# Multi-layer hybrid attention with product-key expert rows, convolution and gated mixing

A Trainium2 kernel in raw Bass, and a series of changes to it. Each change is traced through the code, then its result is given.

The kernel runs five engine programs that are ordered only by counted semaphores. SP streams weight units through a four-slot `ring`, the PE turns them into numbered chunks in `psP`, and ScalarE empties each chunk, with `proj_ready` and `chunk_taken` counting in both directions. Between the first attention section and the two later layers, VectorE picks 128 expert rows per token, and Pool gathers them into the seven slots of `rowbuf`. For each of the 256 gathers, which bring one row per partition, VectorE takes a dot product with `xs`, ScalarE applies Gelu and scales the result by the routing weight in `pidx[2]`, and VectorE adds the weighted value half to `x_sb`. `row_summed` hands each slot back to Pool, and `peer_added` starts the later layers.

## The inputs

The reference program's inputs, by name, type and shape:

~~~text
x: float32 [1, 256, 2048]
positions: int32 [1, 256]
mix_norm_g: float32 [1, 2048]
w_in: float32 [1, 2048, 11344]
b_forget: float32 [1, 16]
b_gate: float32 [1, 4096]
mla_q_latent_g: float32 [1, 512]
w_q_up: float32 [1, 512, 3072]
mla_kv_latent_g: float32 [1, 512]
w_kv_up: float32 [1, 512, 4096]
mla_q_norm_g: float32 [1, 192]
mla_k_norm_g: float32 [1, 192]
fox_q_norm_g: float32 [1, 128]
fox_k_norm_g: float32 [1, 128]
w_out: float32 [1, 4096, 2048]
ffn_norm_g: float32 [1, 2048]
w_peer_q: float32 [1, 2048, 2048]
peer_sub_keys: float32 [1, 8, 2, 128, 128]
peer_u: float32 [1, 16384, 2048]
peer_v: float32 [1, 16384, 2048]
w_in_2: float32 [2, 2048, 7680]
diff_lambda_2: float32 [2, 4, 64]
diff_head_gain_2: float32 [2, 128]
conv_dw_2: float32 [2, 31, 512]
conv_b_2: float32 [2, 512]
conv_ln_g_2: float32 [2, 512]
conv_ln_b_2: float32 [2, 512]
conv_pw_2: float32 [2, 512, 512]
w_out_2: float32 [2, 2048, 2048]
ln_g_2: float32 [2, 2048]
ln_b_2: float32 [2, 2048]
rel_bias_2: float32 [32, 12]
~~~

## The kernel

This version passes the check below. Parts that the changes do not touch are left out, as marked.

~~~python
import math
from contextlib import ExitStack
import numpy as np
import concourse.bass as bass
from concourse import mybir
F32 = mybir.dt.float32
U32 = mybir.dt.uint32
I32 = mybir.dt.int32
ALU = mybir.AluOpType
ACT = mybir.ActivationFunctionType
AX = mybir.AxisListType.X
P = 128
S = 256
TT = S // P
D = 2048
DC = D // P
HG = 4
ROPE = 64
LAT = 512
LC = LAT // P
UNIT = 2048
RING = 4
NEG = -1.0e30
PH = 8
TOPK = 16
NK = 128
LAYERS2 = 2
ALPHA = (2 * LAYERS2) ** 0.25
TAPS = 31
CC = 4
CONV_UNITS = 76
SLOTS = PH * TOPK
GBUFS = 7
COLS = [("mix_g", 16), ("ffn_g", 16), ("b_gate", 32), ("qlat_g", 4), ("kvlat_g", 4), ("mq_g", 1), ("mk_g", 1),
        ("fq_g", 1), ("fk_g", 1), ("b_forget", 1), ("conv_w", 2 * CC * TAPS), ("conv_b", 2 * CC),
        ("cln_g", 2 * CC), ("cln_b", 2 * CC), ("head_g", 2)]
COL = {}
NCOLS = 0
# ... lines 39 to 41 left out
KONST = [("ident", P), ("iota", P), ("ones", P), ("eps6", 1), ("eps5", 1), ("lsc128", 1), ("lsc192", 1), ("one", 1)]
KOL = {}
NKONST = 0
for _name, _n in KONST:
    KOL[_name] = NKONST
    NKONST += _n
GROUPS = (["fox"] * 4 + ["mla"] * 4) + (["diff"] + ["dil"] * 2) * LAYERS2
N1 = 8
PARTS = {"fox": ["q", "k", "v"], "mla": ["q", "r", "k", "v"], "diff": ["q", "k", "v"], "dil": ["q", "k", "v"]}
C_CQ, C_CKV, C_SMALL, C_GATE = 0, 1, 2, 3
CHUNK = {}
_c = C_GATE + 8
for _g in range(N1):
    for _p in PARTS[GROUPS[_g]]:
        CHUNK[(_g, _p)] = _c
        _c += 1
C_OUT1 = _c
C_PQ = C_OUT1 + 4
_c = C_PQ + 4
C_L2 = []
C_PW = []
C_OUT2 = []
for _l in range(LAYERS2):
    C_L2.append(_c)
    _c += 6
    for _g in range(N1 + 3 * _l, N1 + 3 * _l + 3):
        for _p in PARTS[GROUPS[_g]]:
            CHUNK[(_g, _p)] = _c
            _c += 1
    C_PW.append(_c)
    C_OUT2.append(_c + 1)
    _c += 5
U_LAT, U_GATE, U_FOX = 0, 8, 40
U_MLA = U_FOX + 48
U_OUT1 = U_MLA + 16
U_PQ = U_OUT1 + 32
U_L2 = [U_PQ + 16 + CONV_UNITS * _l for _l in range(LAYERS2)]
N_UNITS = U_L2[-1] + CONV_UNITS
def before(seq, n):
    return sum(seq[:n])
def rope_before(n):
    return before([2 if k == "mla" else 1 for k in GROUPS], n)
def pass_before(n):
    return before([2 if k == "diff" else 1 for k in GROUPS], n)
def diff_before(n):
    return before([1 if k == "diff" else 0 for k in GROUPS], n)
class Count:
    def __init__(self, eng, sem):
        self.eng, self.sem, self.n, self.off = eng, sem, 0, 0
    def add(self, ins):
        ins.then_inc(self.sem, 1)
        self.n += 1
    def own(self, back=0):
        self.eng.wait_ge(self.sem, self.off + (self.n - back))
    def link(self, ins):
        self.add(ins)
        self.own()
    def enter(self, i, per):
        self.n0, self.per, self.off = self.n, per, i * per
    def leave(self, trips):
        assert self.n - self.n0 == self.per, (self.n - self.n0, self.per)
        self.n, self.off = self.n0 + self.per * trips, 0
def build(nc, a, out):
    with ExitStack() as ctx:
        def sb(name, shape, dt=F32):
            return ctx.enter_context(nc.sbuf_tensor(name, shape, dt))
        def sem(name):
            return ctx.enter_context(nc.semaphore(name))
        x_sb = sb("x_sb", [P, TT, D])
        hT = sb("hT", [P, DC, S])
        ring = sb("ring", [P, RING, UNIT])
        big = sb("big", [P, 128 * S])
        cols = sb("cols", [P, NCOLS])
        kst = sb("kst", [P, NKONST])
        small = sb("small", [P, 640])
        aux = sb("aux", [P, 2048])
        psA = ctx.enter_context(nc.psum_tensor("psA", [P, 4, 512], F32))
        psP = ctx.enter_context(nc.psum_tensor("psP", [P, 4, 512], F32))
        f_scratch = nc.dram_tensor("f_scratch", (16, S), F32, kind="Internal")
        b_scratch = nc.dram_tensor("b_scratch", (12, 384), F32, kind="Internal")
# ... lines 122 to 124 left out
        def kc(name, p=P):
            return kst[0:p, KOL[name]:KOL[name] + 1]
        def col(name, i=0):
            return cols[:, COL[name] + i:COL[name] + i + 1]
        def v3(ap, b):
            return ap.rearrange("p (a b) -> p a b", b=b)
        def v4(ap, b, c):
            return ap.rearrange("p (a b c) -> p a b c", b=b, c=c)
        def rep(ap, n):
            return ap.unsqueeze(len(ap.shape)).to_broadcast(list(ap.shape) + [n])
        def over(ap, n):
            return ap.unsqueeze(1).to_broadcast([ap.shape[0], n] + list(ap.shape[1:]))
        at = [0]
        def take(n):
            at[0] += n
            return small[:, at[0] - n:at[0]]
# ... lines 141 to 161 left out
        def bg(start, n):
            return big[:, start:start + n]
# ... lines 164 to 175 left out
        cqT, ckvT = v3(bg(30720, 1024), S), v3(bg(31744, 1024), S)
        xs = v3(bg(16384, 4096), D)
        wsmall = v3(bg(25088, 1280), 80)
        lat = [v3(q_raw[0], LAT), v3(q_raw[1], LAT)]
        fz, fabs, flog, FT = (big[0:16, 22016 + S * i:22016 + S * (i + 1)] for i in range(4))
        ropt = aux[:, 768:1280]
        mask384 = aux[:, 0:384]
        rq_g, rk_g, freq = aux[:, 384:448], aux[:, 448:512], aux[:, 512:544]
        rarg = aux[:, 544:544 + 128]
        rk_i = aux[:, 672:672 + 64]
        convh = v3(bg(4096, CC * (S + TAPS - 1)), S + TAPS - 1)
        cacc = v3(bg(5240, 1024), S)
# ... lines 188 to 193 left out
        ln_g, ln_b = bg(8192, D), bg(10240, D)
        buck, lnc, brow = big[0:32, 22016:22400], big[0:12, 22400:22784], big[0:12, 22784:23168]
        relb = big[0:32, 23168:23180]
        flip = bg(23552, P)
        hank = v3(bg(18944, 12 * S), S)
        dlam = aux[:, 0:256]
        dprod = aux[:, 256:384]
        skT = v3(bg(0, 2048), NK)
        pqT = [v3(bg(2048, 1024), S), v3(bg(3072, 1024), S)]
        sc = [v3(bg(24576, 1024), NK), v3(bg(25600, 1024), NK)]
        vals, idxu, idxf = bg(26624, 512), bg(27136, 512).bitcast(U32), bg(27648, 512)
        cand, eq = bg(28160, 2048), bg(30208, 2048)
        posu, posh = bg(32256, 128).bitcast(U32), bg(32384, 128).bitcast(U32)
        posx, topv, tope = bg(32512, 128), bg(32640, 128), aux[:, 1536:1664]
        pidx = [aux[:, 256 * i:256 * (i + 1)] for i in range(3)]
        eid = [aux[:, 768 + SLOTS * t:768 + SLOTS * (t + 1)].bitcast(U32) for t in range(TT)]
        dots = aux[:, 1024:1280]
        gelus = aux[:, 1280:1536]
        grow = bg(20480, D)
        rowbuf = [bg(o, 2 * D) for o in (4096, 8192, 12288, 20480, 0, 24576, 28672)]
        arrived = [sem(f"unit_arrived{i}") for i in range(RING)]
        unit_used = sem("unit_used")
        x_in, in_in = sem("x_in"), sem("in_in")
        proj_ready, chunk_taken = sem("proj_ready"), sem("chunk_taken")
        act_own, dve_own, pool_own = sem("act_own"), sem("dve_own"), sem("pool_own")
        xs_ready, xt_done, xt_act, xt_dve = sem("xs_ready"), sem("xt_done"), sem("xt_act"), sem("xt_dve")
        rope_arg, rope_sin = sem("rope_arg"), sem("rope_sin")
        f_abs, f_log, f_cum, f_back = sem("f_abs"), sem("f_log"), sem("f_cum"), sem("f_back")
        lat_rs, lat_scaled, latT_done, latT_ready = sem("lat_rs"), sem("lat_scaled"), sem("latT_done"), sem("latT_ready")
        fqT_done, fq_ready = sem("fqT_done"), sem("fq_ready")
        ss_ready, rs_ready, qk_ready = sem("ss_ready"), sem("rs_ready"), sem("qk_ready")
        t1_done, qT_ready, kT_ready = sem("t1_done"), sem("qT_ready"), sem("kT_ready")
        s_done, shifted, exp_done, p_ready = sem("s_done"), sem("shifted"), sem("exp_done"), sem("p_ready")
        pT_done, PT_ready, y_done, y_taken = sem("pT_done"), sem("PT_ready"), sem("y_done"), sem("y_taken")
        x_added = sem("x_added")
        sk_in, sc_done, sc_taken = sem("sk_in"), sem("sc_done"), sem("sc_taken")
        top_sub, top_exp, topk_done = sem("top_sub"), sem("top_exp"), sem("topk_done")
        row_in = [sem(f"row_in{b}") for b in range(GBUFS)]
        grow_in, ids_ready, dot_done = sem("grow_in"), sem("ids_ready"), sem("dot_done")
        gelu_done, row_summed, peer_added = sem("gelu_done"), sem("row_summed"), sem("peer_added")
        b_in, b_row_done, b_row, b_out, hank_in, flip_done, flip_taken = (
            sem(n) for n in ("b_in", "b_row_done", "b_row", "b_out", "hank_in", "flip_done", "flip_taken"))
        h_pad, h_ready, conv_done, pw_in = (sem(n) for n in ("h_pad", "h_ready", "conv_done", "pw_in"))
        lam_dot, lam_exp = sem("lam_dot"), sem("lam_exp")
        ysq_ready, y_copied, yss_done, yrs_ready = sem("ysq_ready"), sem("y_copied"), sem("yss_done"), sem("yrs_ready")
        cm_done, cc_ready, csq_ready, cv_done, crs_ready, cn_ready, conv_act, merged_all = (
            sem(n) for n in ("cm_done", "cc_ready", "csq_ready", "cv_done", "crs_ready", "cn_ready",
                             "conv_act", "merged_all"))
        lnrow_in, ln_mean, ln_rs, x_norm, out_sem = (
            sem(n) for n in ("lnrow_in", "ln_mean", "ln_rs", "x_norm", "out_sem"))
        psA_q = psA[:, 0:2, :].rearrange("p b (h s) -> p (b h) s", s=S)
        psA_k = psA[:, 2:4, :].rearrange("p b (h s) -> p (b h) s", s=S)
        block = ctx.enter_context(nc.Block())
        def pairN(c):
            return psP[:, 2 * (c % 2):2 * (c % 2) + 2, :]
        def pairT(c):
            return pairN(c).rearrange("p b (h s) -> p (b h) s", s=S)
        def f0(n):
            return {"fox": 16 + 4 * n, "mla": 4 * (n - 4), "diff": 0, "dil": 4 * ((n - N1) % 3)}[GROUPS[n]]
        def slots(lo, hi):
            for g in range(lo, hi + 1):
                yield (g if g < hi else None), (g - 1 if g > lo else None)
        sections = [(0, N1)] + [(N1 + 3 * l, N1 + 3 * l + 3) for l in range(LAYERS2)]
        @block.sync
        def _(sp):
            def load(u, s, src, i=0, per=0):
                if u >= RING:
                    sp.wait_ge(unit_used, i * per + (u - RING + 1))
                n = src.shape[2] * src.shape[1]
                sp.dma_start(ring[:, s, 0:n].rearrange("p (k n) -> p k n", n=src.shape[2]), src).then_inc(arrived[s], 16)
            def rows(w):
                return w.rearrange("(k p) n -> p k n", p=P)
            def stream_n(u0, w, c0, chunks=1):
                per = w.shape[0] // 512
                for c in range(chunks):
                    for q in range(per):
                        u = u0 + per * c + q
                        load(u, u % RING, rows(w[512 * q:512 * (q + 1), c0 + 512 * c:c0 + 512 * (c + 1)]))
            def stream_t(u0, w, c0, n):
                with sp.Fori(0, n // RING) as i:
                    for s in range(RING):
                        load(u0 + s, s, rows(w[:, bass.ds(i * 512 + (c0 + P * s), P)]), i, RING)
            w_in = a["w_in"]
            at_ = dict(zip(("cq", "ckv", "pe", "fq", "fk", "fv", "f", "gates"), (0, 512, 1024, 1088, 3136, 5184, 7232, 7248)))
            stream_n(0, w_in, 0, 2)
            stream_t(U_GATE, w_in, at_["gates"], 32)
            for g in range(4):
                for m, name in enumerate(("fq", "fk", "fv")):
                    stream_n(U_FOX + 12 * g + 4 * m, w_in, at_[name] + 512 * g)
            for j in range(4):
                qu = a["w_q_up"].rearrange("(k p) (h d) -> p k h d", p=P, d=192)[:, :, HG * j:HG * (j + 1), :]
                ku = a["w_kv_up"].rearrange("(k p) (h d) -> p k h d", p=P, d=256)[:, :, HG * j:HG * (j + 1), :]
                for s, part in enumerate((qu[:, :, :, 0:P], qu[:, :, :, P:192], ku[:, :, :, 0:P], ku[:, :, :, P:256])):
                    sp.wait_ge(unit_used, U_MLA + 4 * j + s - RING + 1)
                    n = HG * part.shape[3]
                    dst = ring[:, s, 0:LC * n].rearrange("p (k h d) -> p k h d", k=LC, h=HG)
                    for k in range(LC):
                        sp.dma_start(dst[:, k], part[:, k]).then_inc(arrived[s], 16)
            stream_n(U_OUT1, a["w_out"], 0, 4)
            stream_t(U_PQ, a["w_peer_q"], 0, 16)
            for l in range(LAYERS2):
                w = a["w_in_2"][l]
                u = U_L2[l]
                aq, ak, av, ag, bq, bk, bv, bg_, cu, cglu, cg = (int(o) for o in np.cumsum([0] + [512] * 4 + [1024] * 4 + [512] * 2))
                for c0, n in ((cu, 4), (cglu, 4), (ag, 4), (bg_, 8), (cg, 4)):
                    stream_t(u, w, c0, n)
                    u += n
                for c0 in (aq, ak, av, bq, bk, bv, bq + 512, bk + 512, bv + 512):
                    stream_n(u, w, c0)
                    u += 4
                stream_n(u, a["w_out_2"][l], 0, 4)
        @block.gpsimd
        def _(pool):
            own = Count(pool, pool_own)
            pool.wait_ge(f_cum, 1)
            pool.dma_start(f_scratch.ap(), FT).then_inc(f_back, 16)
            pool.wait_ge(f_back, 16)
            pool.dma_start(Fk_bc, bass.AP(tensor=f_scratch, offset=0, ap=[[0, P], [S, 16], [1, S]])).then_inc(f_back, 16)
            pool.wait_ge(xs_ready, 2)
            pool.dma_start(skT, a["sub_keys"]).then_inc(sk_in, 16)
            pool.dma_start(grow, bass.AP(tensor=a["ffn_row"].tensor, offset=0, ap=[[0, P], [1, D]])).then_inc(grow_in, 16)
            for t in range(TT):
                pool.wait_ge(ids_ready, t + 1)
                for k in range(SLOTS):
                    g = SLOTS * t + k
                    if g == 4:
                        pool.wait_ge(topk_done, 1)
                    if g >= GBUFS:
                        pool.wait_ge(row_summed, g - GBUFS + 1)
                    pool.indirect_dma_start(out=rowbuf[g % GBUFS], out_offset=None, in_=a["peer_uv"],
                                            in_offset=bass.IndirectOffsetOnAxis(ap=eid[t][:, k:k + 1], axis=0)).then_inc(row_in[g % GBUFS], 16)
            pool.wait_ge(peer_added, 1)
            for dst, name in ((buck, "bucket_hot"), (lnc, "log_count"), (relb, "rel_bias"), (flip, "flip")):
                pool.dma_start(dst, a[name]).then_inc(b_in, 16)
            for l in range(LAYERS2):
                pool.dma_start(pw, a["conv_pw"][l]).then_inc(pw_in, 16)
                pool.dma_start(dlam, a["diff_lambda"][l]).then_inc(pw_in, 16)
                if l == 0:
                    pool.memset(convh[:, :, 0:TAPS - 1], 0.0).then_inc(h_pad, 1)
                    pool.wait_ge(b_row, 1)
                    pool.dma_start(b_scratch.ap(), brow).then_inc(b_out, 16)
                    pool.wait_ge(b_out, 16)
                    pool.dma_start(hank, bass.AP(tensor=b_scratch, offset=0, ap=[[1, P], [384, 12], [1, S]])).then_inc(hank_in, 16)
                    pool.wait_ge(h_pad, 1)
                pool.wait_ge(h_ready, l + 1)
                w4 = cols[:, COL["conv_w"] + l * CC * TAPS:COL["conv_w"] + (l + 1) * CC * TAPS].rearrange("p (c k) -> p c k", k=TAPS)
                bias4 = cols[:, COL["conv_b"] + l * CC:COL["conv_b"] + (l + 1) * CC]
                T = nc.gpsimd.tensor_tensor
                for k in range(TAPS):
                    shifted_h = convh[:, :, k:k + S]
                    wk = w4[:, :, k:k + 1].to_broadcast([P, CC, S])
                    if k == 0:
                        own.link(T(cacc, shifted_h, wk, ALU.mult))
                        own.link(T(cacc, cacc, rep(bias4, S), ALU.add))
                    else:
                        own.link(T(csq, shifted_h, wk, ALU.mult))
                        own.link(T(cacc, cacc, csq, ALU.add))
                pool.sem_inc(conv_done, 1)
                pool.wait_ge(y_taken, N1 + 3 * l + 3)
                pool.dma_start(ln_g, bass.AP(tensor=a["ln_g"].tensor, offset=l * D, ap=[[0, P], [1, D]])).then_inc(lnrow_in, 16)
                pool.dma_start(ln_b, bass.AP(tensor=a["ln_b"].tensor, offset=l * D, ap=[[0, P], [1, D]])).then_inc(lnrow_in, 16)
                pool.wait_ge(x_norm, l + 1)
            pool.dma_start(out, x_sb[:, :, :]).then_inc(out_sem, 16)
            pool.wait_ge(out_sem, 16)
        @block.scalar
        def _(act):
            own = Count(act, act_own)
            A = nc.scalar.activation
            act.dma_start(x_sb[:, :, :], a["x"]).then_inc(x_in, 16)
            for dst, name in ((kst[:, :], "konst"), (cols[:, :], "cols"), (wsmall, "w_small"), (posi, "positions"),
                              (mask384, "mask384"), (rq_g, "rope_q_g"), (rk_g, "rope_k_g"), (freq, "freq")):
                act.dma_start(dst, a[name]).then_inc(in_in, 16)
            act.wait_ge(x_in, 16)
            act.wait_ge(in_in, 16 * 8)
            def rsqrt_(dst, src, scale, eps, bias=None):
                own.link(A(dst, src, ACT.Ln, bias=kc(eps), scale=scale))
                return A(dst, dst, ACT.Exp, scale=-0.5, **({} if bias is None else {"bias": kc(bias)}))
            def norm_x(e):
                for t in range(TT):
                    own.link(A(xs[:, t, :], x_sb[:, t, :], ACT.Square, accum_out=rs_x[:, t:t + 1]))
                own.link(rsqrt_(rs_x, rs_x, 1.0 / D, "eps6"))
                for t in range(TT):
                    ins = A(xs[:, t, :], x_sb[:, t, :], ACT.Copy, scale=rs_x[:, t:t + 1])
                    if t == TT - 1:
                        ins.then_inc(xs_ready, 1)
            def take_xT(e, gain):
                for r in range(0, 8, 2):
                    act.wait_ge(xt_done, 8 * e + r + 1)
                    for j in range(2):
                        c = 2 * r + j
                        src = psA[:, r % 4, S * j:S * (j + 1)]
                        ins = A(hT[:, c, :], src, ACT.Copy, scale=col(gain, c)) if gain else A(hT[:, c, :], src, ACT.Copy)
                    ins.then_inc(xt_act, 1)
            def proj(c):
                act.wait_ge(proj_ready, c + 1)
# ... lines 389 to 403 left out
            for t in range(TT):
                A(sqr[:, ROPE * t:ROPE * (t + 1)], psP[:, 0, ROPE * t:ROPE * (t + 1)], ACT.Square,
                  accum_out=sspe[:, t:t + 1])
            A(fz, psP[0:16, 1, 0:S], ACT.Identity, bias=cols[0:16, COL["b_forget"]:COL["b_forget"] + 1]).then_inc(chunk_taken, 1)
            act.wait_ge(f_abs, 1)
            own.link(A(flog, fabs, ACT.Exp, scale=-1.0))
# ... lines 410 to 422 left out
            act.wait_ge(fqT_done, 1)
            A(Fq, psA[:, 0, 0:32].rearrange("p (t h) -> p t h", h=16), ACT.Copy).then_inc(fq_ready, 1)
            def groups(lo, hi):
                for g, n in slots(lo, hi):
# ... lines 427 to 429 left out
                    if kg:
# ... lines 431 to 436 left out
                        else:
                            A(q2, pairN(c), ACT.Copy, scale=scale).then_inc(chunk_taken, 1)
                    if kn:
                        act.wait_ge(t1_done, rope_before(n) + 1)
                        gain = {"fox": "fq_g", "mla": "mq_g"}.get(kn)
                        (A(qT, psA_q, ACT.Copy, scale=col(gain)) if gain else
                         A(qT, psA_q, ACT.Copy)).then_inc(qT_ready, 1)
                    if kg == "mla":
                        c = CHUNK[(g, "r")]
# ... lines 446 to 448 left out
                    if kn == "mla":
                        act.wait_ge(t1_done, rope_before(n) + 2)
                        A(qrT, v3(psA[:, 0, :], S), ACT.Copy).then_inc(qT_ready, 1)
                    if kg:
                        c = CHUNK[(g, "k")]
# ... lines 454 to 458 left out
                    if kn:
                        for u in range(2 if kn == "diff" else 1):
                            act.wait_ge(shifted, pass_before(n) + u + 1)
                            W = S1 if u else S0
                            for j in range(HG):
                                A(W[:, j, 0:P], W[:, j, 0:P], ACT.Exp, bias=negm[:, j:j + 1], accum_out=lsum[:, j:j + 1])
                                ins = A(W[:, j, P:384], W[:, j, P:384], ACT.Exp, bias=negm[:, 4 + j:5 + j],
                                        accum_out=lsum[:, 4 + j:5 + j])
                            ins.then_inc(exp_done, 1)
                    if kg in ("fox", "mla"):
                        act.wait_ge(ss_ready, g + 1)
                        dk = 128 if kg == "fox" else 192
                        own.link(A(rs, ss, ACT.Ln, bias=kc("eps6"), scale=1.0 / dk))
                        A(rs[:, 0:8], rs[:, 0:8], ACT.Exp, scale=-0.5, bias=kc(f"lsc{dk}"))
                        A(rs[:, 8:16], rs[:, 8:16], ACT.Exp, scale=-0.5).then_inc(rs_ready, 1)
                    if kg:
                        c = CHUNK[(g, "v")]
                        proj(c)
                        A(v3(v_raw[g % 2], 512), pairN(c), ACT.Copy).then_inc(chunk_taken, 1)
                    if kn:
                        act.wait_ge(pT_done, n + 1)
                        A(PT, psA[:, :, 0:384], ACT.Copy).then_inc(PT_ready, 1)
                    if kn == "diff":
                        l = diff_before(n)
                        act.wait_ge(y_done, n + 1)
                        A(v3(sqk, S), psA[:, :, 0:S], ACT.Square).then_inc(ysq_ready, 1)
                        act.wait_ge(yss_done, l + 1)
                        own.link(A(v3(sqk, 512), psA[:, 0:2, :], ACT.Ln, bias=kc("eps5"), scale=1.0 / P))
                        A(sqk, sqk, ACT.Exp, scale=-0.5).then_inc(yrs_ready, 1)
            groups(*sections[0])
            def out_proj(c0, e0):
                for i in range(4):
                    proj(c0 + i)
                    if i >= 2:
                        act.wait_ge(x_added, e0 + i - 1)
                    A(v3(v_raw[i % 2], 512), pairN(c0 + i), ACT.Copy).then_inc(chunk_taken, 1)
            out_proj(C_OUT1, 0)
            act.wait_ge(x_added, 4)
            norm_x(1)
            take_xT(1, "ffn_g")
            for i in range(4):
                proj(C_PQ + i)
                A(pqT[i % 2], pairT(C_PQ + i), ACT.Copy).then_inc(chunk_taken, 1)
            for t in range(TT):
                act.wait_ge(top_sub, t + 1)
                A(tope, tope, ACT.Exp).then_inc(top_exp, 1)
            for g in range(TT * SLOTS):
                act.wait_ge(dot_done, g + 1)
                own.link(A(gelus[:, g:g + 1], dots[:, g:g + 1], ACT.Gelu))
                A(gelus[:, g:g + 1], gelus[:, g:g + 1], ACT.Copy, scale=pidx[2][:, g:g + 1]).then_inc(gelu_done, 1)
            for l in range(LAYERS2):
                take_xT(2 + l, None)
                c0 = C_L2[l]
                proj(c0)
                A(convh[:, :, TAPS - 1:], pairT(c0), ACT.Copy).then_inc(chunk_taken, 1)
                proj(c0 + 1)
                A(v3(sqq, S), pairT(c0 + 1), ACT.Sigmoid).then_inc(chunk_taken, 1)
                for k in range(4):
                    proj(c0 + 2 + k)
                    A(merged[:, 4 * k:4 * k + 4, :], pairT(c0 + 2 + k), ACT.Silu).then_inc(chunk_taken, 1)
                act.wait_ge(lam_dot, l + 1)
                A(lamv[:, 2:4], lamv[:, 0:2], ACT.Exp).then_inc(lam_exp, 1)
                groups(*sections[1 + l])
                act.wait_ge(cc_ready, l + 1)
                A(csq, cacc, ACT.Square).then_inc(csq_ready, 1)
                act.wait_ge(cv_done, l + 1)
                rsqrt_(crs, psA[:, 1, 0:S], 1.0 / 512, "eps5").then_inc(crs_ready, 1)
                act.wait_ge(cn_ready, l + 1)
                A(cacc, cacc, ACT.Silu).then_inc(conv_act, 1)
                proj(C_PW[l])
                A(csq, pairT(C_PW[l]), ACT.Copy).then_inc(chunk_taken, 1)
                out_proj(C_OUT2[l], 4 + 4 * l)
                act.wait_ge(ln_mean, l + 1)
                for t in range(TT):
                    own.link(A(xs[:, t, :], x_sb[:, t, :], ACT.Square, bias=nmean[:, t:t + 1], accum_out=rs_x[:, t:t + 1]))
                rsqrt_(rs_x, rs_x, 1.0 / D, "eps5").then_inc(ln_rs, 1)
        @block.tensor
        def _(pe):
            MM = nc.tensor.matmul
            TR = nc.tensor.transpose
            def landed(u):
                more = min(max(u - u % RING + RING - U_MLA, 0), 16) // RING
                return 16 * (u // RING + 1 + more * (LC - 1))
            def unit(u):
                pe.wait_ge(arrived[u % RING], landed(u))
                return ring[:, u % RING, :]
            def free(c):
                if c >= 2:
                    pe.wait_ge(chunk_taken, c - 1)
# ... lines 548 to 562 left out
            def projT(c, u0, src):
                free(c)
                for j in range(4):
                    w = v3(unit(u0 + j), P)
                    for k in range(DC):
                        last = MM(pairT(c)[:, j, :], w[:, k, :], src[:, k, :], start=(k == 0), stop=(k == DC - 1))
                    if j < 3:
                        last.then_inc(unit_used, 1)
                last.then_inc(proj_ready, 1)
                pe.wait_ge(proj_ready, c + 1)
                pe.sem_inc(unit_used, 1)
# ... lines 574 to 588 left out
            def x_transposes(e, src):
                for r in range(8):
                    if r >= 4:
                        pe.wait_ge((xt_act, xt_dve)[r % 2], 4 * e + r // 2 - 1)
                    for j in range(2):
                        for t in range(TT):
                            c = 2 * r + j
                            last = TR(psA[:, r % 4, S * j + P * t:S * j + P * (t + 1)], src[:, t, P * c:P * (c + 1)], ident)
                    last.then_inc(xt_done, 1)
                pe.wait_ge(xt_act, 4 * (e + 1))
                pe.wait_ge(xt_dve, 4 * (e + 1))
# ... lines 600 to 625 left out
            def groups(lo, hi, ubase):
                for g, n in slots(lo, hi):
# ... lines 628 to 632 left out
                    def project(part):
                        c = CHUNK[(g, part)]
                        if kg == "mla":
                            u = U_MLA + 4 * (g - 4) + PARTS["mla"].index(part)
                            projN(c, u, 1, cqT if part in "qr" else ckvT, 256 if part == "r" else 512)
                        else:
                            projN(c, ubase + 12 * (g - lo) + 4 * PARTS[kg].index(part), 4, hT)
# ... lines 640 to 666 left out
                    if kn:
                        pe.wait_ge(qT_ready, rope_before(n + 1))
                        pe.wait_ge(kT_ready, rope_before(n + 1))
                        for u in range(2 if kn == "diff" else 1):
                            if u:
                                pe.wait_ge(shifted, pass_before(n) + 1)
                            for j in range(HG):
                                for t, (lo_, hi_) in enumerate(((0, P), (P, 384))):
# ... lines 675 to 683 left out
                                    else:
                                        last = MM(o, qT[:, j, P * t:P * (t + 1)], kT[:, j, 0:nk], start=True, stop=True)
                            last.then_inc(s_done, 1)
                    if kg:
                        project("v")
                    if kn:
                        pe.wait_ge(p_ready, n + 1)
                        for j in range(HG):
                            for b in range(3):
                                last = TR(psA[:, j, P * b:P * (b + 1)], S0[:, j, P * b:P * (b + 1)], ident)
                        last.then_inc(pT_done, 1)
                        pe.wait_ge(PT_ready, n + 1)
                        pe.wait_ge(chunk_taken, CHUNK[(n, "v")] + 1)
                        for j in range(HG):
                            MM(psA[:, j, 0:S], v4_[:, 0, j, :], PT[:, j, 0:S], start=True, stop=False)
                            last = MM(psA[:, j, P:S], v4_[:, 1, j, :], PT[:, j, S:384], start=False, stop=True)
                        last.then_inc(y_done, 1)
                    if kn == "diff":
# ... lines 702 to 704 left out
                        for b in range(2):
                            last = MM(psA[:, b, :], ones, sqk[:, 512 * b:512 * (b + 1)], start=True, stop=True)
                        last.then_inc(yss_done, 1)
            groups(0, N1, U_FOX)
            pe.wait_ge(y_taken, N1)
            for i in range(4):
                projN(C_OUT1 + i, U_OUT1 + 8 * i, 8, merged)
            pe.wait_ge(xs_ready, 2)
            x_transposes(1, xs)
            pe.wait_ge(sk_in, 16)
            for i in range(5):
                if i < 4:
                    projT(C_PQ + i, U_PQ + 4 * i, hT)
                if i > 0:
                    n = i - 1
                    pe.wait_ge(chunk_taken, C_PQ + n + 1)
                    if n >= 2:
                        pe.wait_ge(sc_taken, n - 1)
                    for j in range(4):
                        for t in range(TT):
                            last = MM(psA[:, 2 * (n % 2) + j // 2, S * (j % 2) + P * t:S * (j % 2) + P * (t + 1)],
                                      pqT[n % 2][:, j, P * t:P * (t + 1)], skT[:, 4 * n + j, :], start=True, stop=True)
                    last.then_inc(sc_done, 1)
            for l in range(LAYERS2):
                if l == 0:
                    pe.wait_ge(peer_added, 1)
                else:
                    pe.wait_ge(x_norm, l)
                x_transposes(2 + l, x_sb)
                for k in range(6):
                    projT(C_L2[l] + k, U_L2[l] + 4 * k, hT)
                if l == 0:
                    pe.wait_ge(b_in, 64)
                    MM(psA[0:12, 0, 0:384], relb, buck, start=True, stop=True).then_inc(b_row_done, 1)
                    pe.wait_ge(hank_in, 16)
                    for r in range(3):
                        if r == 0:
                            pe.wait_ge(b_row, 1)
                        else:
                            pe.wait_ge(flip_taken, r)
                        for j in range(4):
                            last = MM(psA[:, j, 0:S], flip, hank[:, 4 * r + j, :], start=True, stop=True)
                        last.then_inc(flip_done, 1)
                    pe.wait_ge(flip_taken, 3)
                groups(*sections[1 + l], U_L2[l] + 24)
                pe.wait_ge(y_taken, sections[1 + l][1])
                pe.wait_ge(conv_done, l + 1)
                for c in range(CC):
                    last = MM(psA[:, 0, 0:S], ones, cacc[:, c, :], start=(c == 0), stop=(c == CC - 1))
                last.then_inc(cm_done, 1)
                pe.wait_ge(csq_ready, l + 1)
                for c in range(CC):
                    last = MM(psA[:, 1, 0:S], ones, csq[:, c, :], start=(c == 0), stop=(c == CC - 1))
                last.then_inc(cv_done, 1)
                pe.wait_ge(conv_act, l + 1)
                pe.wait_ge(pw_in, 32 * (l + 1))
                free(C_PW[l])
                for j in range(4):
                    for k in range(CC):
                        last = MM(pairT(C_PW[l])[:, j, :], pw[:, k, P * j:P * (j + 1)], cacc[:, k, :], start=(k == 0), stop=(k == CC - 1))
                last.then_inc(proj_ready, 1)
                pe.wait_ge(merged_all, l + 1)
                for i in range(4):
                    projN(C_OUT2[l] + i, U_L2[l] + 60 + 4 * i, 4, merged)
        @block.vector
        def _(dve):
            V = nc.vector
# ... lines 772 to 774 left out
            def take_xT(e, gain):
                for r in range(1, 8, 2):
                    dve.wait_ge(xt_done, 8 * e + r + 1)
                    for j in range(2):
                        c = 2 * r + j
                        src = psA[:, r % 4, S * j:S * (j + 1)]
                        ins = (V.tensor_scalar(hT[:, c, :], src, col(gain, c), None, ALU.mult) if gain
                               else V.tensor_copy(hT[:, c, :], src))
                    ins.then_inc(xt_dve, 1)
# ... lines 784 to 834 left out
            def soft_a(n, u):
                dve.wait_ge(s_done, pass_before(n) + u + 1)
                W = S1 if u else S0
# ... lines 838 to 931 left out
            def add_out(c0, alpha):
                for i in range(4):
                    dve.wait_ge(chunk_taken, c0 + i + 1)
                    xv = x_sb[:, :, 512 * i:512 * (i + 1)]
                    w = v3(v_raw[i % 2], 512)
                    if alpha is None:
                        xa.link(V.tensor_tensor(xv, xv, w, ALU.add))
                    else:
                        xa.link(V.scalar_tensor_tensor(out=xv, in0=xv, scalar=alpha, in1=w, op0=ALU.mult, op1=ALU.add))
            add_out(C_OUT1, None)
            take_xT(1, "ffn_g")
            dve.wait_ge(grow_in, 16)
            link(V.tensor_tensor(xs, xs, over(grow, TT), ALU.mult))
            vals4 = vals.rearrange("p (i t k) -> p i t k", t=TT, k=TOPK)
# ... lines 946 to 961 left out
            for n in range(4):
                dve.wait_ge(sc_done, n + 1)
                b = sc[n % 2]
                link(V.tensor_copy(b, psA[:, 2 * (n % 2):2 * (n % 2) + 2, :].rearrange("p b (h s) -> p (b h) s", s=NK)))
                dve.sem_inc(sc_taken, 1)
                top16([(b[:, 2 * j + t, :], vals4[:, 4 * n + j, t, :], idx4[:, 4 * n + j, t, :])
                       for j in range(4) for t in range(TT)])
# ... lines 969 to 971 left out
            for t in range(TT):
# ... lines 973 to 978 left out
                tv = v3(topv, TOPK)
                link(V.tensor_tensor(v3(tope, TOPK), tv, tv[:, :, 0:1].to_broadcast([P, PH, TOPK]), ALU.subtract))
                dve.sem_inc(top_sub, 1)
                for c, (op, amount) in enumerate(((ALU.logical_shift_right, 4), (ALU.bitwise_and, 15))):
                    link(V.tensor_scalar(posh, posu, amount, None, op))
                    link(V.tensor_copy(posx, posh))
                    link(V.tensor_tensor(v3(eq, TOPK), rep(posx, TOPK), over(iota[:, 0:TOPK], P), ALU.is_equal))
                    link(V.tensor_tensor(e4, e4, d5[:, :, c, t, :].unsqueeze(2).to_broadcast([P, PH, TOPK, TOPK]), ALU.mult))
                    link(V.tensor_reduce(pidx[c][:, P * t:P * (t + 1)], v3(eq, TOPK), AX, ALU.add))
                link(V.scalar_tensor_tensor(out=posx, in0=pidx[0][:, P * t:P * (t + 1)], scalar=float(NK), in1=pidx[1][:, P * t:P * (t + 1)],
                                            op0=ALU.mult, op1=ALU.add))
                link(V.tensor_copy(eid[t], posx))
                dve.sem_inc(ids_ready, 1)
                dve.wait_ge(top_exp, t + 1)
                link(V.tensor_reduce(ss[:, 0:8], v3(tope, TOPK), AX, ALU.add))
                link(V.reciprocal(ss[:, 8:16], ss[:, 0:8]))
                link(V.tensor_tensor(v3(pidx[2][:, P * t:P * (t + 1)], TOPK), v3(tope, TOPK), rep(ss[:, 8:16], TOPK), ALU.mult))
            dve.sem_inc(topk_done, 1)
            dot, xr = Count(dve, dot_done), Count(dve, row_summed)
            for g in range(TT * SLOTS + 1):
                if g < TT * SLOTS:
                    u = rowbuf[g % GBUFS][:, 0:D]
                    dve.wait_ge(row_in[g % GBUFS], 16 * (g // GBUFS + 1))
                    dot.add(V.tensor_tensor_reduce(out=u, in0=u, in1=xs[:, g // SLOTS, :], scale=1.0, scalar=0.0,
                                                   op0=ALU.mult, op1=ALU.add, accum_out=dots[:, g:g + 1]))
                if g > 0:
                    r = g - 1
                    dve.wait_ge(gelu_done, r + 1)
                    if r > 0:
                        xr.own()
                    xv = x_sb[:, r // SLOTS, :]
                    xr.add(V.scalar_tensor_tensor(out=xv, in0=rowbuf[r % GBUFS][:, D:2 * D], scalar=gelus[:, r:r + 1], in1=xv,
                                                  op0=ALU.mult, op1=ALU.add))
            xr.own()
            dve.sem_inc(peer_added, 1)
            for l in range(LAYERS2):
                take_xT(2 + l, None)
                c0 = C_L2[l]
                dve.wait_ge(chunk_taken, c0 + 2)
                h = convh[:, :, TAPS - 1:]
                link(V.tensor_tensor(h, h, v3(sqq, S), ALU.mult))
                dve.sem_inc(h_ready, 1)
                lam_init = 0.8 - 0.6 * math.exp(-0.3 * l)
                dve.wait_ge(pw_in, 32 * (l + 1))
                dl = v3(dlam, 64)
                for i in range(2):
                    link(V.tensor_tensor(dprod[:, 64 * i:64 * i + 64], dl[:, 2 * i, :], dl[:, 2 * i + 1, :], ALU.mult))
                link(V.tensor_reduce(lamv[:, 0:2], v3(dprod, 64), AX, ALU.add))
                dve.sem_inc(lam_dot, 1)
                dve.wait_ge(lam_exp, l + 1)
                link(V.tensor_tensor(lamv[:, 4:5], lamv[:, 3:4], lamv[:, 2:3], ALU.subtract))
                link(V.tensor_scalar(lamv[:, 4:5], lamv[:, 4:5], -lam_init, None, ALU.add))
                link(V.tensor_scalar(headg[:, l:l + 1], col("head_g", l), 1.0 - lam_init, None, ALU.mult))
                if l == 0:
                    dve.wait_ge(b_row_done, 1)
                    link(V.tensor_tensor(brow, psA[0:12, 0, 0:384], lnc, ALU.add))
                    dve.sem_inc(b_row, 1)
                    for r in range(3):
                        dve.wait_ge(flip_done, r + 1)
                        own.add(V.tensor_copy(bias2[:, 4 * r:4 * r + 4, 0:P], psA[:, :, P:S]))
                        link(V.tensor_copy(bias2[:, 4 * r:4 * r + 4, P:384], psA[:, :, 0:S]))
                        dve.sem_inc(flip_taken, 1)
                groups(*sections[1 + l])
                dve.wait_ge(cm_done, l + 1)
                link(V.tensor_scalar(cmean, psA[:, 0, 0:S], 1.0 / 512, None, ALU.mult))
                link(V.tensor_tensor(cacc, cacc, over(cmean, CC), ALU.subtract))
                dve.sem_inc(cc_ready, 1)
                dve.wait_ge(crs_ready, l + 1)
                link(V.tensor_tensor(cacc, cacc, over(crs, CC), ALU.mult))
# ... lines 1048 to 1050 left out
                own.own()
                dve.sem_inc(cn_ready, 1)
                dve.wait_ge(chunk_taken, C_PW[l] + 1)
                link(V.tensor_tensor(merged[:, 12:16, :], merged[:, 12:16, :], csq, ALU.mult))
                dve.sem_inc(merged_all, 1)
                add_out(C_OUT2[l], ALPHA)
                link(V.tensor_reduce(nmean, x_sb[:, :, :], AX, ALU.add, negate=True))
# ... lines 1058 to 1066 left out
def vec(v):
    return np.ascontiguousarray(v.reshape(-1, P).T)
def bucket(d):
    df = np.maximum(d, 1).astype(np.float32)
    large = 16 + (np.log(df / np.float32(16)) / np.float32(math.log(2048 / 16)) * np.float32(16)).astype(np.int32)
    return np.where(d < 16, d, np.minimum(large, 31))
# ... lines 1073 to 1119 left out
def kernel(**inputs):
    import concourse.bacc as bacc
    from concourse.bass_utils import run_bass_kernel_spmd
    arrays = {f"in_{k}": v for k, v in layouts({k: np.asarray(v) for k, v in inputs.items()}).items()}
    nc = bacc.Bacc("TRN2", target_bir_lowering=False, num_devices=1)
    aps = {k[3:]: nc.dram_tensor(k, v.shape, mybir.dt.from_np(v.dtype), kind="ExternalInput").ap() for k, v in arrays.items()}
    out = nc.dram_tensor("out_x", (P, TT, D), F32, kind="ExternalOutput").ap()
    build(nc, aps, out)
    r = run_bass_kernel_spmd(nc, [arrays], core_ids=[0])
    y = r.results[0]["out_x"]
    return np.ascontiguousarray(y.transpose(1, 0, 2).reshape(1, S, D))
~~~

## The check

Each version is built for the chip and then run in the instruction-level simulator with its race detector on. The run must end, and the outputs must be finite and agree with the reference within bounds. A version can fail by a data race (a PSUM bank conflict among them), a semaphore race, a deadlock, NaN or inf, wrong values, a read of memory that it has not written, or a refusal by the build. The simulator fills memory that was never written with NaN and refuses most reads of bytes that still belong to an earlier tile.

## Change 1, to the kernel above

~~~diff
--- before.py
+++ after.py
@@ -209,8 +209,10 @@
         eid = [aux[:, 768 + SLOTS * t:768 + SLOTS * (t + 1)].bitcast(U32) for t in range(TT)]
         dots = aux[:, 1024:1280]
         gelus = aux[:, 1280:1536]
+        diag = [aux[:, 1664:1792], aux[:, 1792:1920]]
         grow = bg(20480, D)
         rowbuf = [bg(o, 2 * D) for o in (4096, 8192, 12288, 20480, 0, 24576, 28672)]
+        prod = [hT[:, 8 * i:8 * i + 8, :].rearrange("p a b -> p (a b)") for i in range(2)]
         arrived = [sem(f"unit_arrived{i}") for i in range(RING)]
         unit_used = sem("unit_used")
         x_in, in_in = sem("x_in"), sem("in_in")
@@ -230,7 +232,8 @@
         top_sub, top_exp, topk_done = sem("top_sub"), sem("top_exp"), sem("topk_done")
         row_in = [sem(f"row_in{b}") for b in range(GBUFS)]
         grow_in, ids_ready, dot_done = sem("grow_in"), sem("ids_ready"), sem("dot_done")
-        gelu_done, row_summed, peer_added = sem("gelu_done"), sem("row_summed"), sem("peer_added")
+        gelu_done, diag_ready, row_summed = sem("gelu_done"), sem("diag_ready"), sem("row_summed")
+        peer_done, peer_added = sem("peer_done"), sem("peer_added")
         b_in, b_row_done, b_row, b_out, hank_in, flip_done, flip_taken = (
             sem(n) for n in ("b_in", "b_row_done", "b_row", "b_out", "hank_in", "flip_done", "flip_taken"))
         h_pad, h_ready, conv_done, pw_in = (sem(n) for n in ("h_pad", "h_ready", "conv_done", "pw_in"))
@@ -504,8 +507,7 @@
                 A(tope, tope, ACT.Exp).then_inc(top_exp, 1)
             for g in range(TT * SLOTS):
                 act.wait_ge(dot_done, g + 1)
-                own.link(A(gelus[:, g:g + 1], dots[:, g:g + 1], ACT.Gelu))
-                A(gelus[:, g:g + 1], gelus[:, g:g + 1], ACT.Copy, scale=pidx[2][:, g:g + 1]).then_inc(gelu_done, 1)
+                A(gelus[:, g:g + 1], dots[:, g:g + 1], ACT.Gelu).then_inc(gelu_done, 1)
             for l in range(LAYERS2):
                 take_xT(2 + l, None)
                 c0 = C_L2[l]
@@ -725,6 +727,17 @@
                             last = MM(psA[:, 2 * (n % 2) + j // 2, S * (j % 2) + P * t:S * (j % 2) + P * (t + 1)],
                                       pqT[n % 2][:, j, P * t:P * (t + 1)], skT[:, 4 * n + j, :], start=True, stop=True)
                     last.then_inc(sc_done, 1)
+            for t in range(TT):
+                acc = (psA, psP)[t]
+                for k in range(SLOTS):
+                    g = SLOTS * t + k
+                    pe.wait_ge(diag_ready, g + 1)
+                    for d in range(4):
+                        last = MM(acc[:, d, :], diag[g % 2], rowbuf[g % GBUFS][:, D + 512 * d:D + 512 * (d + 1)], start=(k == 0),
+                                  stop=(k == SLOTS - 1))
+                    last.then_inc(row_summed, 1)
+            pe.wait_ge(row_summed, TT * SLOTS)
+            pe.sem_inc(peer_done, 1)
             for l in range(LAYERS2):
                 if l == 0:
                     pe.wait_ge(peer_added, 1)
@@ -994,22 +1007,23 @@
                 link(V.reciprocal(ss[:, 8:16], ss[:, 0:8]))
                 link(V.tensor_tensor(v3(pidx[2][:, P * t:P * (t + 1)], TOPK), v3(tope, TOPK), rep(ss[:, 8:16], TOPK), ALU.mult))
             dve.sem_inc(topk_done, 1)
-            dot, xr = Count(dve, dot_done), Count(dve, row_summed)
+            dot = Count(dve, dot_done)
             for g in range(TT * SLOTS + 1):
                 if g < TT * SLOTS:
-                    u = rowbuf[g % GBUFS][:, 0:D]
                     dve.wait_ge(row_in[g % GBUFS], 16 * (g // GBUFS + 1))
-                    dot.add(V.tensor_tensor_reduce(out=u, in0=u, in1=xs[:, g // SLOTS, :], scale=1.0, scalar=0.0,
-                                                   op0=ALU.mult, op1=ALU.add, accum_out=dots[:, g:g + 1]))
+                    if g >= 2:
+                        dot.own(1)
+                    dot.add(V.tensor_tensor_reduce(out=prod[g % 2], in0=rowbuf[g % GBUFS][:, 0:D], in1=xs[:, g // SLOTS, :], scale=1.0,
+                                                   scalar=0.0, op0=ALU.mult, op1=ALU.add, accum_out=dots[:, g:g + 1]))
                 if g > 0:
                     r = g - 1
                     dve.wait_ge(gelu_done, r + 1)
-                    if r > 0:
-                        xr.own()
-                    xv = x_sb[:, r // SLOTS, :]
-                    xr.add(V.scalar_tensor_tensor(out=xv, in0=rowbuf[r % GBUFS][:, D:2 * D], scalar=gelus[:, r:r + 1], in1=xv,
-                                                  op0=ALU.mult, op1=ALU.add))
-            xr.own()
+                    if r >= 2:
+                        dve.wait_ge(row_summed, r - 1)
+                    V.tensor_scalar(diag[r % 2], ident, gelus[:, r:r + 1], pidx[2][:, r:r + 1], ALU.mult, ALU.mult).then_inc(diag_ready, 1)
+            dve.wait_ge(peer_done, 1)
+            for t in range(TT):
+                link(V.tensor_tensor(x_sb[:, t, :], x_sb[:, t, :], (psA, psP)[t][:, :, :].rearrange("p a b -> p (a b)"), ALU.add))
             dve.sem_inc(peer_added, 1)
             for l in range(LAYERS2):
                 take_xT(2 + l, None)
~~~

The weighted sum of value rows moves from DVE updates of `x_sb` to PE matmuls of `diag` with `rowbuf` accumulating in `psA` and `psP`, while the dot products write `prod`, a view of `hT`. Two things are to be checked: whether every earlier reader of `hT`, `psA` and `psP` has finished before these writes, and whether `row_summed` frees a `rowbuf` slot only after both its readers are done.

The last earlier readers of `hT` are the four `projT(C_PQ + i, ...)`. The PE issues the fourth before the score matmuls that bring `sc_done` to 4, and VectorE waits for that count before any dot product. The Trainium skill, "TensorE: Matmul & The Clock Gate", states that matmuls complete in program order, so `prod` is written after those reads. VectorE's four copies out of `psA` are linked and stand before its first `diag`, and the PE's first sum waits for `diag_ready` 1. ScalarE's last earlier read of `psP` fills `pqT`, and the PE waited for its `chunk_taken`, `C_PQ + 4`.

Row `g` passes through `dot_done`, `gelu_done` and `diag_ready`, each awaited at `g + 1`, before four matmuls read columns `D` to `2D`; the last one increments `row_summed`. Gather `g + 7` waits for `row_summed` at `g + 1`, so both halves have been read. `dot.own(1)` and `row_summed` at `r - 1` protect the two `prod` and two `diag` buffers. Each quarter of `acc` is one bank started at `k == 0`, and `pidx[2]` enters once, in `diag`.

Verdict: it passes the check.

Result: the version passed the check.

## Change 2, on top of change 1

~~~diff
--- before.py
+++ after.py
@@ -507,7 +507,8 @@
                 A(tope, tope, ACT.Exp).then_inc(top_exp, 1)
             for g in range(TT * SLOTS):
                 act.wait_ge(dot_done, g + 1)
-                A(gelus[:, g:g + 1], dots[:, g:g + 1], ACT.Gelu).then_inc(gelu_done, 1)
+                own.link(A(gelus[:, g:g + 1], dots[:, g:g + 1], ACT.Gelu))
+                A(gelus[:, g:g + 1], gelus[:, g:g + 1], ACT.Copy, scale=pidx[2][:, g:g + 1]).then_inc(gelu_done, 1)
             for l in range(LAYERS2):
                 take_xT(2 + l, None)
                 c0 = C_L2[l]
~~~

ScalarE again follows each Gelu with a Copy that scales the `gelus` column by `pidx[2]`, and `gelu_done` moves to that Copy. Two things are to be checked: whether `pidx[2]` is complete before ScalarE reads it as a scale, and whether each row's weight in `diag` contains the factor from `pidx[2]` exactly once.

VectorE writes `pidx[2][:, P * t:P * (t + 1)]` in the last line of each pass over `t`, and both passes stand before `dve.sem_inc(topk_done, 1)` and before the first dot product. ScalarE reads column `g` of `pidx[2]` only after `act.wait_ge(dot_done, g + 1)`, and that count comes from a dot product issued behind those writes. The scale operand is complete when it is read. The Gelu is linked before the Copy that reads its column, and `gelu_done` sits on the Copy, so VectorE reads a finished column.

After the Copy, `gelus[:, g:g + 1]` holds the Gelu times `pidx[2]`. VectorE then builds `diag[r % 2]` as `ident` times `gelus[:, r:r + 1]` times `pidx[2][:, r:r + 1]`. The factor therefore enters every row's weight twice. It is `tope` times the reciprocal of its sum over 16 entries, a softmax weight below one, so its square shrinks the rows unequally. The PE sums the rows with these weights, and `x_sb` receives a wrong expert output that the later layers carry to `out`.

Verdict: it gives wrong values.

Result: the version gave wrong values.

~~~text
output 0 (1, 256, 2048): relative error 2.528e-01 (under 2e-2 is asked for); farthest at (0, 115, 1879): -2.3499038219451904 for -0.098063625395298
~~~

## Change 3, to the kernel above

~~~diff
--- before.py
+++ after.py
@@ -504,8 +504,7 @@
                 A(tope, tope, ACT.Exp).then_inc(top_exp, 1)
             for g in range(TT * SLOTS):
                 act.wait_ge(dot_done, g + 1)
-                own.link(A(gelus[:, g:g + 1], dots[:, g:g + 1], ACT.Gelu))
-                A(gelus[:, g:g + 1], gelus[:, g:g + 1], ACT.Copy, scale=pidx[2][:, g:g + 1]).then_inc(gelu_done, 1)
+                A(gelus[:, g:g + 1], dots[:, g:g + 1], ACT.Gelu).then_inc(gelu_done, 1)
             for l in range(LAYERS2):
                 take_xT(2 + l, None)
                 c0 = C_L2[l]
~~~

ScalarE now issues only the Gelu for each gathered row and increments `gelu_done` on it, without the following Copy scaled by `pidx[2]`. Two things are to be checked: whether `gelu_done` covers the write of the `gelus` column that VectorE reads as its scalar, and whether the factor in `pidx[2]` still multiplies each row added to `x_sb`.

ScalarE writes `gelus[:, g:g + 1]` with one Gelu after `act.wait_ge(dot_done, g + 1)`, and `gelu_done` is incremented by that instruction. VectorE waits for `gelu_done` at `r + 1` before its `scalar_tensor_tensor` takes `scalar=gelus[:, r:r + 1]`. Each column has one writer, and its completion is what VectorE waits for, so this read is ordered.

`pidx[2]` receives the routing weights: `tope` times the reciprocal of its sum over the 16 picks of a head. The removed Copy, with `scale=pidx[2][:, g:g + 1]`, was what brought them into the sum. The dot product uses `scale=1.0` and the key half of the row, so `dots` lacks the factor. The update multiplies `rowbuf[r % GBUFS][:, D:2 * D]` by `gelus` and adds `xv`, with no third factor. Each of the 128 rows of a token is thus added with routing weight one, where the 16 weights of a head should sum to one. `x_sb` gets a far too large expert term, and `x_transposes(2, x_sb)` passes it to the later layers and to `out`.

Verdict: it gives wrong values.

Result: the version gave wrong values.

~~~text
output 0 (1, 256, 2048): relative error 1.203e+00 (under 2e-2 is asked for); farthest at (0, 94, 1981): 2.1568758487701416 for -3.8732125759124756
~~~
